# A change to a kernel

A Trainium2 kernel in raw Bass. Each change is traced through the code before it is run; then its result is given, and at the end why.

## The inputs

From the reference program:

~~~python
D_MODEL = 1024
BATCH = 1
SEQ = 256
DEPTH = 2
GRID_W = 64
CTX_LEN = 256
N_EVEN = (DEPTH + 1) // 2
N_ODD = DEPTH // 2
C_HYENA = D_MODEL // 2
C_NA = D_MODEL - C_HYENA
NA_HEAD_DIM = 32
NA_HEADS = C_NA // NA_HEAD_DIM
NA_WIN_R = 8
NA_WIN_C = 16
NA_QB = 16
NA_BAND = NA_QB + NA_WIN_C
HYENA_ORDER = 2
HYENA_SHORT = 3
HYENA_EMB = 33
HYENA_BANDS = (HYENA_EMB - 1) // 2
HYENA_FILTER_HID = 64
HYENA_FAST_DECAY = 0.3
HYENA_SLOW_DECAY = 1.5
HYENA_TARGET = 1e-2
F_GROUPS = 4
D_FF = 2816
N_EXPERTS = 8
TOP_K = 2
D_FF_EXPERT = 3584
N_MOD = 6
EPS = 1e-6
NEG_INF = -1e30
N_MIXERS = 2
N_RET = (DEPTH + 1) // 2
N_S5 = DEPTH // 2
RET_HEADS = 4
RET_DK = D_MODEL // RET_HEADS
RET_DV = 2 * RET_DK
RET_QK = RET_HEADS * RET_DK
RET_V = RET_HEADS * RET_DV
RET_PROJ = 2 * RET_QK + 2 * RET_V
RET_CHUNK = 128
ROPE_BASE = 10000.0
S5_GROUP = 16
S5_GROUPS = D_MODEL // S5_GROUP
S5_STATE = 64
DT_MIN = 1e-3
DT_MAX = 1e-1
CONV_W = 3
_drawn_inputs = setup_inputs
def setup_inputs(seed=0):
    out = dict(first_inputs(seed))
    for name, value in second_inputs(seed + 1).items():
        if name != "x":
            out[name + "_2"] = value
    return out
def setup_inputs(seed=0):
    import zlib
    import numpy as np
    out = dict(_drawn_inputs(seed))
    spreads = {}
    factors = {'hy_f_b1': 2.96,
     'hy_f_b2': 3.605,
     'na_rpb': 4.767,
     's5_lam_re_2': 64.0,
     's5_log_dt_2': 120.672,
     's5_b_re_2': 192.016,
     's5_b_im_2': 23.382,
     's5_c_re_2': 172.856,
     's5_c_im_2': 25.269,
     'ffn_conv_b_2': 5.171,
     'final_norm_g_2': 22.693,
     'hy_f_freq': 3.258,
     's5_lam_im_2': 5.511,
     'hy_short_b': 2.702,
     'b_router': 2.708}
    for name, (base, spread) in spreads.items():
        noise = np.random.default_rng([zlib.crc32(name.encode()), seed]).standard_normal(out[name].shape)
        drawn = base * np.exp(spread * noise) if base else spread * noise
        out[name] = __import__('jax').numpy.asarray(drawn.astype(out[name].dtype))
    for name, factor in factors.items():
        out[name] = (out[name] * factor).astype(out[name].dtype)
    return out
~~~

## The kernel

This version passes the check below. Parts that the changes do not touch are left out, as marked.

~~~python
import math
from contextlib import ExitStack
import numpy as np
import concourse.bass as bass
from concourse import mybir
F32 = mybir.dt.float32
F32R = mybir.dt.float32r
I32 = mybir.dt.int32
U32 = mybir.dt.uint32
ACT = mybir.ActivationFunctionType
ALU = mybir.AluOpType
AX = mybir.AxisListType
P = 128
D = 1024
KD = D // P
SEQ = 256
TT = SEQ // P
EPS = 1e-6
NEG = -1e30
BANK = 512
# ... lines 21 to 34 left out
EXPERTS = 8
FFE = 3584
RET_HEADS = 4
RET_DK = 256
# ... lines 39 to 42 left out
RING = 7
# ... lines 44 to 50 left out
class Chain:
    def __init__(self, eng, own):
        self.eng, self.own, self.n = eng, own, {}
    def step(self, ins, sem=None):
        sem = sem or self.own
        self.n[sem.name] = self.n.get(sem.name, 0) + 1
        ins.then_inc(sem, 1)
        return sem, self.n[sem.name]
    def link(self, ins, sem=None):
        self.eng.wait_ge(*self.step(ins, sem))
class LoopChain:
    def __init__(self, eng, own, rnd, per):
        self.eng, self.own, self.rnd, self.per, self.n = eng, own, rnd, per, 0
    def link(self, ins):
        self.n += 1
        ins.then_inc(self.own, 1)
        self.eng.wait_ge(self.own, self.rnd * self.per + self.n)
class Stream:
    def __init__(self, items, landed, done, earlier, done_earlier):
        self.items, self.landed, self.done = items, landed, done
        self.earlier, self.done_earlier = earlier, done_earlier
# ... lines 72 to 74 left out
    def need(self, pe, i):
        pe.wait_ge(self.landed[i % RING], 16 * (self.earlier[i % RING] + i // RING + 1))
    def wait_done(self, eng, i):
        eng.wait_ge(self.done, self.done_earlier + i + 1)
# ... lines 79 to 88 left out
MOE_CHUNKS = FFE // BANK
MOE_STEPS = MOE_CHUNKS + 2
# ... lines 91 to 97 left out
def build(nc, A, out):
    with ExitStack() as ctx:
# ... lines 100 to 102 left out
        def sem(name):
            if name not in sems:
                sems[name] = ctx.enter_context(nc.semaphore(name))
            return sems[name]
# ... lines 107 to 118 left out
        landed = [sem(f"landed{i}") for i in range(RING)]
        sa = Stream(items, landed, sem("tiles_done"), [0] * RING, 0)
        moe_first = len(items)
# ... lines 122 to 138 left out
        sbm = Stream(items, [sem(f"landed_b{i}") for i in range(RING)], sem("tiles_done"), [0] * RING, moe_first)
        ring = sb("ring", [P, RING, TILE])
        X = sb("X", [P, TT, D])
        H = sb("H", [P, TT, D])
# ... lines 143 to 149 left out
        ident = sb("ident", [P, P])
        ones = sb("ones", [P, P])
        vec = sb("vec", [P, 360])
        small = sb("small", [P, 160])
        small_i = sb("small_i", [P, 16], I32)
# ... lines 155 to 157 left out
        PS = [ctx.enter_context(nc.psum_tensor(f"bank{i}", [P, BANK], F32)) for i in range(8)]
        def at(off, *shape, parts=P):
            n = int(np.prod(shape))
            assert off + n <= ARENA
            v = arena[0:parts, off:off + n]
            names = "abcd"[:len(shape)]
            if len(shape) > 1:
                v = v.rearrange(f"p ({' '.join(names)}) -> p {' '.join(names)}",
                                **{k: s for k, s in zip(names[1:], shape[1:])})
            return v
        def slot(i):
            return ring[:, i % RING, :]
        def cols_of(i, k):
            return slot(i).rearrange("p (k n) -> p k n", k=k)
        def bank(i, a=None):
            return PS[i][:, :] if a is None else PS[i][:, :].rearrange("p (a b) -> p a b", a=a)
# ... lines 174 to 193 left out
        def ada_part(i):
            return AD[:, D * i:D * (i + 1)]
# ... lines 196 to 251 left out
        GB_LOADS = {n: i for i, n in enumerate(["hy", "ctx", "ffn", "four", "moe", "fin0", "fin1"])}
        RET_TILES = 2 * RET_HEADS
        HID_FFN, HID_CF = 0, [FF // 256, 2 * (FF // 256)]
        GAIN_USES = {"ffn": 2, "four": 3, "moe": 4, "fin0": 5, "fin1": 9}
# ... lines 256 to 262 stand in the diff
        NEXT = 2 * COLS
        CAND = 2 * E8
        SPLIT = 4
        HALF = TILE // 2
        WH = [parts(f"w_high{i}", arena_at, HALF * i, HALF) for i in range(SPLIT)]
# ... lines 268 to 286 stand in the diff
        MS = [hidden[:, BANK * i:BANK * (i + 1)] for i in range(2)]
        MSX = [hidden[:, D + P * i:D + P * (i + 1)] for i in range(2)]
        def in_ad(off, *shape):
            n = int(np.prod(shape))
            v = AD[:, 4 * D + off:4 * D + off + n]
            return v if len(shape) == 1 else v.rearrange("p (a b) -> p a b", b=shape[1])
        LG, M8, IDXF, MASK = (in_ad(TT * E8 * i, TT, E8) for i in range(4))
        IDX = in_ad(TT * E8 * 4, TT, E8).bitcast(U32)
# ... lines 295 to 301 stand in the diff
        EID_R = in_ad(720 + 2 * TT * NEXT, COLS)
        NT = len(moe_tiles)
        HALVES = 2 * NT
        tile_at = {t: i for i, t in enumerate(moe_tiles)}
        USED_FREE = SPLIT
# ... lines 307 to 328 stand in the diff
                src = A["moe_w2"][0].rearrange("e r n -> (e r) n")[bass.ds(e * FFE + (BANK * c + 256 * h), 256), :]
            else:
                src = A["moe_" + kind][0].rearrange("e r n -> (e r) n")[bass.ds(e * D + BANK * h, BANK), BANK * c:BANK * (c + 1)]
            j = moe_first + i
            act.dma_start(cols_of(j, 2 if kind == "w2" else 4), src.rearrange("(k p) n -> p k n", p=P)).then_inc(sa.landed[j % RING], 16)
        def moe_pool(pool, gain):
# ... lines 335 to 338 left out
            pool.dma_start(IOTA, A["t_iota"]).then_inc(sem("route_landed"), 16)
            pool.dma_start(BEFORE, A["t_before"]).then_inc(sem("route_landed"), 16)
            gain("fin0", A["final_g"])
        def moe_tensor(pe):
# ... lines 343 to 347 left out
            pe.wait_ge(sem("route_ready"), 2)
            pe.matmul(PS[1][:, 0:8], BEFORE, MASK[:, 0, :], start=True, stop=True)
            pe.matmul(PS[1][:, 8:16], BEFORE, MASK[:, 1, :], start=True, stop=False)
# ... lines 351 to 356 stand in the diff
                        mm = pe.matmul(PS[k // 4][:, P * (k % 4):P * (k % 4) + P], H[:, t, P * k:P * k + P], PM[:, t, :],
# ... lines 358 to 377 stand in the diff
                            first, last = c == 0 and q == 0, c == MOE_CHUNKS - 1 and q == 3
                        else:
                            high, low, k, n = XGH, XGL, 2 * q + m, 0
                            first, last = k == 0, k == KD - 1
# ... lines 382 to 386 left out
                    mm.then_inc(sem("w_used"), 1)
                def extra(kind, c, h, b):
                    w = cols_of(moe_first + tile_at[kind, c, h], 2 if kind == "w2" else 4)
                    for k in range(2 if kind == "w2" else 4):
                        for n in range(4):
                            if kind == "w2":
                                q = 2 * h + k
                                mm = pe.matmul(PS[b][32 * n:32 * n + 32, 0:SEQ], MHTX[c % 2][:, 32 * q:32 * q + 32], w[:, k, SEQ * n:SEQ * n + SEQ],
                                               start=c + q == 0, stop=c == MOE_CHUNKS - 1 and q == 3)
                            else:
                                mm = pe.matmul(PS[b][32 * n:32 * n + 32, 0:P], XGX[:, 4 * h + k, :], w[:, k, P * n:P * n + P],
                                               start=h + k == 0, stop=h == 1 and k == 3)
                    mm.then_inc(sem("tile_used"), 1)
                def tiles(kind, c, b, bx):
# ... lines 401 to 418 stand in the diff
                            pe.wait_ge(sem("moe_silu"), g * MOE_CHUNKS + c)
                        tiles("w1", c, 0, 1)
                    if c == MOE_CHUNKS:
                        pe.wait_ge(sem("moe_silu"), g * MOE_CHUNKS + MOE_CHUNKS)
                        pe.wait_ge(sem("pick_ready"), g + 2)
                        gather()
                    if 1 <= c <= MOE_CHUNKS:
# ... lines 426 to 468 stand in the diff
            act.wait_ge(sem("route_ready"), 1)
# ... lines 470 to 475 stand in the diff
            act.wait_ge(sem("route_ready"), 4)
            first = act.value_load(small_i[0:1, 0:1], min_val=0, max_val=EXPERTS - 1)
            sa.wait_done(act, moe_first - 1)
            for i in range(AHEAD):
# ... lines 480 to 529 stand in the diff
                        hidden_high(c)
                    if c == 1:
                        split("w3", c, 0, 2)
                        hidden_high(c)
                        split("w3", c, 2, 4)
                    elif c < MOE_CHUNKS:
# ... lines 536 to 542 stand in the diff
        def moe_vector(dve, ch):
            link = ch.link
            dve.wait_ge(sem("route_counted"), 1)
# ... lines 546 to 559 left out
            link(dve.tensor_tensor(out=PW[:, 4, :], in0=PW[:, 3, :], in1=PW[:, 1, :], op=ALU.mult))
            for t in range(TT):
                link(dve.tensor_scalar(GT1[:, t, :], OH[0][:, t, :], PW[:, 3, t:t + 1], None, ALU.mult))
# ... lines 563 to 574 stand in the diff
                link(dve.tensor_copy(GTX[h, :], ada_part(5)[h, SEQ * i:SEQ * i + SEQ]))
            dve.wait_ge(sem("route_counted"), 2)
            for t in range(TT):
                link(dve.scalar_tensor_tensor(out=SLOT[:, t, :], in0=PS[1][:, 8 * t:8 * t + 8], scalar=1.0, in1=MASK[:, t, :],
# ... lines 579 to 595 stand in the diff
            def by_round(dst, values):
                link(dve.tensor_tensor(out=AT_TMP, in0=AT_POS, in1=over(values, COLS), op=ALU.mult))
                link(dve.tensor_reduce(dst, AT_TMP, AX.X, ALU.add))
            by_round(EID_R, EXPV)
            link(dve.tensor_copy(small_i[:, 0:COLS], EID_R), sem("route_ready"))
            link(dve.tensor_copy(small_i[:, COLS:COLS + 2], ROUND_N[:, 0:2]), sem("route_ready"))
# ... lines 602 to 610 left out
            def pick(lk, col):
                for t in range(TT):
                    lk(dve.tensor_copy(CUR[:, t:t + 1], SLOT_R[:, t, col]))
                    lk(dve.tensor_copy(CUR[:, 2 + t:3 + t], GATE_R[:, t, col]))
                for t in range(TT):
# ... lines 616 to 621 stand in the diff
            def tokens_low():
                dve.tensor_tensor(out=XGL[:, 0:4, :], in0=bank(0, 4), in1=XGH[:, 0:4, :], op=ALU.subtract)
                dve.tensor_tensor(out=XGL[:, 4:8, :], in0=bank(1, 4), in1=XGH[:, 4:8, :], op=ALU.subtract).then_inc(sem("xg_low"), 1)
            pick(link, slice(0, 1))
            dve.wait_ge(sem("xg_high"), 1)
            tokens_low()
            def add_scattered():
                for t in range(TT):
                    for n in range(2):
                        x = X[:, t, BANK * n:BANK * n + BANK]
                        ins = dve.tensor_tensor(out=x, in0=x, in1=bank(4 + 2 * t + n), op=ALU.add)
                return ins
            def begin_round(g):
# ... lines 635 to 674 stand in the diff
                        if c == MOE_CHUNKS:
                            dve.wait_ge(sem("xg_high"), g + 2)
                            tokens_low()
                        if c <= MOE_CHUNKS:
                            hidden_low(c - 1)
                    if c == 1:
                        split("w3", c, 0, 2)
                        hidden_low(0)
                        split("w3", c, 2, 4)
                    elif c < MOE_CHUNKS:
# ... lines 685 to 700 stand in the diff
        RT = at(0, RET_HEADS, 384)
        RCOS, RSIN = at(1536, SEQ), at(1792, SEQ)
        RM = [at(2048 + 512 * i, 2, SEQ) for i in range(2)]
# ... lines 704 to 727 left out
        SV = at(17408, 2, SEQ)
        SW = [at(o, 2, SEQ) for o in (19136, 19648, 16384, 16896)]
# ... lines 730 to 735 left out
        def s5_table(eng, j):
# ... lines 737 to 742 left out
            if built:
                eng.wait_ge(done, 2 * built)
# ... lines 745 to 747 left out
            eng.tensor_tensor(out=tmp[1], in0=ca, in1=sb1, op=ALU.mult).then_inc(done, 1)
            eng.wait_ge(done, 2 * built + 1)
            eng.tensor_tensor(out=grid[0], in0=grid[0], in1=tmp[0], op=ALU.subtract)
            eng.tensor_tensor(out=grid[1], in0=grid[1], in1=tmp[1], op=ALU.add).then_inc(done, 1)
        def table_ready(eng, j):
            on_dve = sum(i in DVE_TABLES for i in range(j + 1))
            eng.wait_ge(sem("s5_table_p"), 2 * (j + 1 - on_dve))
            if on_dve:
                eng.wait_ge(sem("s5_table_d"), 2 * on_dve)
# ... lines 757 to 801 left out
        def ret_turn_evac(act, ch, h):
            for t in range(TT):
                act.wait_ge(sem("ret_turned"), 2 * h + t + 1)
                ch.step(act.activation(OTT[:, 4 * h:4 * h + 4, P * t:P * t + P], bank(4 + t, 4), ACT.Copy), sem("ott_ready"))
# ... lines 806 to 815 left out
        def s5_vector(dve, ch, tt, ts, stt, to_period, gain_of, scale_shift, turn_evac, ada_evac):
# ... lines 817 to 841 left out
            stt(CFI, CFI, -1.0, STMP, ALU.mult, ALU.subtract, sem("s5_c"))
            tt(CFR, SCR, along(fr, 32), ALU.mult)
            tt(STMP, SCI, along(fi, 32), ALU.mult)
            tt(CFR, CFR, STMP, ALU.subtract, sem("s5_c"))
# ... lines 846 to 851 left out
            for j in range(S5_TILES):
# ... lines 853 to 864 left out
                for s in range(2):
                    ins = dve.tensor_tensor_scan(SW[j % 4][:, s, :], mag[:, j:j + 1].to_broadcast([P, SEQ]), SV[:, s, :], 0.0,
                                                 ALU.mult, ALU.add)
                ins.then_inc(sem("s5_w"), 1)
# ... lines 869 to 883 left out
        def _(sp):
            def load(st, i, after=None):
                if i >= RING:
                    st.wait_done(sp, i - RING)
                name, src, k = st.items[i]
                sp.dma_start(slot(i).rearrange("p (k n) -> p k n", k=k),
                             src.rearrange("(k p) n -> p k n", p=P)).then_inc(st.landed[i % RING], 16)
# ... lines 891 to 920 left out
            sp.dma_start(out.rearrange("b (t p) d -> p (b t) d", p=P), H[:, :, :]).then_inc(sem("stored"), 16)
            sp.wait_ge(sem("stored"), 16)
        @block.gpsimd
        def _(pool):
# ... lines 925 to 927 left out
            pool.memset(ones[:, :], 1.0).then_inc(sem("pool_filled"), 1)
            pool.dma_start(ident[:, :], A["t_ident"]).then_inc(sem("ident_landed"), 16)
# ... lines 930 to 974 left out
        def _(pe):
# ... lines 976 to 1205 left out
            for f in range(KD):
                g, half = f // 2, f % 2
# ... lines 1208 to 1309 left out
            pe.wait_ge(sem("s5_gelu"), KD)
# ... lines 1311 to 1325 left out
        def _(act):
# ... lines 1327 to 1332 left out
            def mod_evac(g, first):
                act.wait_ge(sem("mod_spread"), g + 1)
                for j in range(2):
                    ch.step(act.activation(first[:, BANK * j:BANK * (j + 1)], bank(j), ACT.Copy), sem("mod_act"))
            def norm_stats(x, count=None, addition=None):
                ch.step(act.activation(ss[:, 2:3], eps, ACT.Sqrt))
                for t in range(TT):
                    if addition is not None and t == 0:
                        act.wait_ge(sem("x_part"), 3 * addition + 2)
                    elif count is not None:
                        act.wait_ge(sem("x_ready"), count)
                    ch.link(act.activation(H[:, t, :], x[:, t, :], ACT.Square, accum_out=ss[:, t:t + 1]))
                    ch.step(act.activation(std[:, t:t + 1], ss[:, t:t + 1], ACT.Sqrt, scale=1.0 / D, bias=eps), sem("norm_std"))
            def turn_evac(name, dst):
                i = TURN[name]
                for t in range(TT):
                    act.wait_ge(sem("norm_turned"), 4 * i + 2 * t + 1)
                    ch.step(act.activation(dst[:, 0:4, P * t:P * t + P], bank(2 * t, 4), ACT.Copy), sem("ht_act"))
            def ada_evac(a):
                for n in range(1, ADA_N, 2):
                    act.wait_ge(sem("ada_summed"), ADA_N * (a - 1) + n + 1)
                    ch.step(act.activation(AD[:, BANK * n:BANK * (n + 1)], bank(n % 4), ACT.Copy), sem("ada_odd"))
            def gated_ffn(st, up, hid_base, conv=None):
                base = st.first[up]
                for j in range(FF // 256):
# ... lines 1358 to 1361 left out
                    if conv is None:
                        ch.step(act.activation(SIL[j % 2], bank(b, 2), ACT.Silu), sem("silu_done"))
                    else:
# ... lines 1365 to 1369 left out
                        ch.step(act.activation(SIL[j % 2], GC[j % 2], ACT.Silu), sem("silu_done"))
# ... lines 1371 to 1379 left out
            ch.step(act.activation(csil, vec[:, 0:24], ACT.Silu), sem("c_silu"))
# ... lines 1381 to 1391 left out
            for i in range(4):
                act.wait_ge(sem("ks_done"), i + 1)
                ch.step(act.activation(KS[:, 0, i, :], bank(4 + i), ACT.Copy), sem("ks_ready"))
            turn_evac("hy", HT)
            for i in range(4, 8):
                act.wait_ge(sem("ks_done"), i + 1)
                ch.step(act.activation(KS[:, 1, i % 4, :], bank(i), ACT.Copy), sem("ks_ready"))
# ... lines 1399 to 1409 left out
            for j in range(2):
                sa.wait_done(act, base + j)
                for m in range(2):
                    src = PS[4 + j][:, SEQ * m:SEQ * m + SEQ].rearrange("p (r c) -> p r c", c=GRID_W)
                    dst = QT[:, 2 * j + m, :].rearrange("p (r c) -> p r c", c=GRID_W)[:, :, ::-1]
                    ins = act.activation(dst, src, ACT.Copy)
                ch.step(ins, sem("qkv_ready"))
            base = sa.first["k_in"]
            for j in range(2):
                sa.wait_done(act, base + j)
                for s, dst in enumerate((KT, KCT)):
                    ch.step(act.activation(dst[:, 2 * j:2 * j + 2, :], bank((6 if j == 0 else 0) + s, 2), ACT.Copy), sem("qkv_ready"))
            sa.wait_done(act, sa.first["v_in"] + 1)
            for s in range(4):
                ch.step(act.activation((V if s < 2 else VC)[:, s % 2, :], bank(2 + s), ACT.Copy), sem("qkv_ready"))
            for o in range(2):
                for t in range(TT):
                    act.wait_ge(sem("hy_turned"), 2 * o + t + 1)
                    ch.step(act.activation(VT[:, t, :], bank(t), ACT.Copy), sem("hy_vt"))
            def context_scores(it):
# ... lines 1430 to 1432 left out
                ch.step(act.activation(NS[it % 2][:, SEQ:2 * SEQ], PS[it % 2][:, SEQ:2 * SEQ], ACT.Copy, scale=HEAD_DIM ** -0.5), sem("na_ctx"))
# ... lines 1434 to 1447 left out
            for t in range(TT):
                act.wait_ge(sem("na_o_turned"), t + 1)
                for k in range(4):
                    src = PS[6 + t][:, P * k:P * k + P].rearrange("p (r c) -> p r c", c=GRID_W)
                    dst = YT[:, 4 + k, P * t:P * t + P].rearrange("p (r c) -> p r c", c=GRID_W)[:, :, ::-1]
                    ins = act.activation(dst, src, ACT.Copy)
# ... lines 1454 to 1785 left out
def shape_tables():
# ... lines 1787 to 1823 left out
    half = RET_DK // 2
# ... lines 1825 to 1877 left out
~~~

## The check

Each version is built for the chip and then run in the instruction-level simulator with its race detector on. The run must end, and the outputs must be finite and agree with the reference within bounds. A version can fail by a data race, a semaphore race, a deadlock, NaN or inf, wrong values, a read of memory that it has not written, or a refusal by the build. The simulator fills memory that was never written with NaN and refuses most reads of bytes that still belong to an earlier tile.

## Change 1, to the kernel above

~~~diff
--- before.py
+++ after.py
@@ -256,7 +256,7 @@
         def parts(name, at_byte, off, *shape):
             return nc.alloc_sbuf_tensor_at(name, [P, *shape], F32R, offset=at_byte + 4 * off)
         E8 = EXPERTS
-        WIDE, EXTRA = P, 32
+        NARROW, WIDE, EXTRA = 64, P, 32
         FULL = WIDE + EXTRA
         MAX_ROUNDS = E8 + SEQ * 2 // (FULL + 1)
         COLS = MAX_ROUNDS + 1
@@ -268,19 +268,21 @@
         WL = [parts(f"w_low{i}", arena_at, HALF * (SPLIT + i), HALF) for i in range(SPLIT)]
         MHTH = [parts(f"hidden_high{i}", arena_at, 8192 + 512 * i, 4, P) for i in range(2)]
         MHTL = [parts(f"hidden_low{i}", arena_at, 9216 + 512 * i, 4, P) for i in range(2)]
+        MHTN = [at(10240 + 256 * i, 2, P) for i in range(2)]
         MHTX = [at(10752 + P * i, P) for i in range(2)]
+        XGF = at(11008, KD, NARROW)
         XGX = at(11520, KD, EXTRA)
         XGH = parts("tokens_high", ad_at, 0, KD, P)
         XGL = parts("tokens_low", ad_at, D, KD, P)
         PM, PMX = at(11776, TT, P), at(12032, TT, EXTRA)
-        PGW, PGX = (at(12096 + 256 * i, TT, P) for i in range(2))
-        PGT = at(12864, SEQ)
+        PGW, PGN, PGX = (at(12096 + 256 * i, TT, P) for i in range(3))
+        PGT = at(12864, 2, SEQ)
         PGTX = at(13376, SEQ)
         YE, YEX = at(13632, D), at(14656, SEQ)
-        GTX = at(15424, SEQ)
+        GTN, GTX = at(14912, BANK), at(15424, SEQ)
         WR = at(15680, KD, EXPERTS)
         BR8 = at(15744, EXPERTS)
-        IOTA, IOTAX, BEFORE = (at(15752 + P * i, P) for i in range(3))
+        IOTA, IOTAN, IOTAX, BEFORE = (at(15752 + P * i, P) for i in range(4))
         CUR = at(16264, 4)
         PW = at(16268, 6, TT)
         hidden = HT[:, :, :].rearrange("p a b -> p (a b)")
@@ -295,7 +297,7 @@
         OH = [in_ad(TT * E8 * (5 + i), TT, E8) for i in range(2)]
         SLOT, GATE, GT1 = (in_ad(TT * E8 * (7 + i), TT, E8) for i in range(3))
         MSUM = in_ad(160, E8)
-        VALID, KIND1, KIND2, SUM1, SUM2, POS, EXPV, BYV = (in_ad(168 + CAND * i, CAND) for i in range(8))
+        VALID, KIND0, KIND1, SUM0, SUM1, POS, EXPV, BYV = (in_ad(168 + CAND * i, CAND) for i in range(8))
         ROUND_N = in_ad(328, 8)
         AT_POS, AT_TMP = in_ad(336, COLS, CAND), in_ad(336 + COLS * CAND, COLS, CAND)
         SLOT_R, GATE_R = in_ad(720, TT, NEXT), in_ad(720 + TT * NEXT, TT, NEXT)
@@ -307,22 +309,22 @@
         def half_of(kind, c, q):
             return 2 * tile_at[kind, c, 0] + q
         AHEAD = 4
-        def all_rounds(eng, body):
+        def all_rounds(eng, narrow, wide):
             eng.wait_ge(sem("route_ready"), 4)
-            n_wide = eng.value_load(small_i[0:1, COLS:COLS + 1], min_val=E8 - 3, max_val=E8 + 2)
-            n_extra = eng.value_load(small_i[0:1, COLS + 1:COLS + 2], min_val=1, max_val=3)
-            with eng.Fori(0, n_wide) as g:
-                body(g, None)
-            with eng.Fori(0, n_extra) as j:
-                body(n_wide + j, j)
-            return n_wide + n_extra
+            n_narrow = eng.value_load(small_i[0:1, COLS:COLS + 1], min_val=1, max_val=E8 - 1)
+            n_wide = eng.value_load(small_i[0:1, COLS + 1:COLS + 2], min_val=1, max_val=E8 - 1)
+            with eng.Fori(0, n_narrow) as g:
+                narrow(g)
+            with eng.Fori(0, n_wide) as j:
+                wide(n_narrow + j, j)
+            return n_narrow + n_wide
         def tile_landed(eng, g, i):
             j = moe_first + i
             eng.wait_ge(sa.landed[j % RING], g * (16 * NT // RING) + 16 * (j // RING + 1))
-        def tile_wait(eng, j, i):
-            eng.wait_ge(sem("tile_used"), j * NT + (i + 1))
-        def used_wait(eng, g, half):
-            eng.wait_ge(sem("w_used"), g * HALVES + (USED_FREE + half + 1))
+        def tile_wait(eng, g, i):
+            eng.wait_ge(sem("tile_used"), g * NT + (RING + i + 1))
+        def used_wait(eng, j, half):
+            eng.wait_ge(sem("w_used"), j * HALVES + (USED_FREE + half + 1))
         def moe_load(act, e, i):
             kind, c, h = moe_tiles[i]
             if kind == "w2":
@@ -351,6 +353,7 @@
             pe.matmul(PS[1][:, 8:16], ones[:, :], MASK[:, 0, :], start=False, stop=True)
             pe.matmul(PS[1][:, 16:24], ones[:, :], MSUM, start=True, stop=True).then_inc(sem("route_counted"), 1)
             pe.matmul(PS[4][:, 0:1], ident[:, :], ones[:, 0:1], start=True, stop=True).then_inc(sem("w_used"), USED_FREE)
+            pe.matmul(PS[4][:, 1:2], ident[:, :], ones[:, 0:1], start=True, stop=True).then_inc(sem("tile_used"), RING)
             def gather():
                 for k in range(KD):
                     for t in range(TT):
@@ -358,20 +361,81 @@
                                        start=t == 0, stop=t == TT - 1)
                 mm.then_inc(sem("gather_done"), 1)
             def turn_gates():
-                for t in range(TT):
-                    mm = pe.transpose(PS[3][:, P * t:P * t + P], PGW[:, t, :], ident[:, :])
+                for i, pg in enumerate((PGW, PGN)):
+                    for t in range(TT):
+                        mm = pe.transpose(PS[3][:, SEQ * i + P * t:SEQ * i + P * t + P], pg[:, t, :], ident[:, :])
                 mm.then_inc(sem("gate_turned"), 1)
             pe.wait_ge(sem("pick_ready"), 1)
             gather()
             turn_gates()
             for i in range(4):
-                mm = pe.matmul(bank(4 + i), PGT[:, 0:P], H[:, 0, 0:BANK], start=True, stop=True)
+                mm = pe.matmul(bank(4 + i), PGT[:, 0, 0:P], H[:, 0, 0:BANK], start=True, stop=True)
             mm.then_inc(sem("scattered"), 1)
-            def body(g, j):
+            def narrow(g):
+                pe.wait_ge(sem("xg_low"), g + 1)
+                for c in range(MOE_STEPS):
+                    if c < MOE_CHUNKS:
+                        if c >= 2:
+                            pe.wait_ge(sem("moe_silu"), g * MOE_CHUNKS + (c - 1))
+                        for h in range(2):
+                            i = tile_at["w1", c, h]
+                            tile_landed(pe, g, i)
+                            w = cols_of(moe_first + i, 4)
+                            for k in range(4):
+                                for n in range(2):
+                                    mm = pe.matmul(PS[c % 2][64 * n:64 * n + 64, 0:SEQ], XGF[:, 4 * h + k, :], w[:, k, SEQ * n:SEQ * n + SEQ],
+                                                   start=h + k == 0, stop=h == 1 and k == 3)
+                            mm.then_inc(sem("tile_used"), 1)
+                    if c == MOE_CHUNKS:
+                        pe.wait_ge(sem("moe_silu"), g * MOE_CHUNKS + MOE_CHUNKS)
+                        pe.wait_ge(sem("pick_ready"), g + 2)
+                        gather()
+                    if 1 <= c <= MOE_CHUNKS:
+                        if c == 1:
+                            pe.wait_ge(sem("x_added"), g + 1)
+                        else:
+                            pe.wait_ge(sem("hid_turned"), g * MOE_CHUNKS + (c - 1))
+                        pe.wait_ge(sem("moe_hid"), g * MOE_CHUNKS + c)
+                        for b in range(2):
+                            o = SEQ * ((c - 1) % 2) + P * b
+                            mm = pe.transpose(PS[7][:, o:o + P], MS[(c - 1) % 2][:, P * b:P * b + P], ident[:, :])
+                        mm.then_inc(sem("moe_turned"), 1)
+                    if c >= 2:
+                        pe.wait_ge(sem("hid_turned"), g * MOE_CHUNKS + (c - 1))
+                        for h in range(2):
+                            i = tile_at["w2", c - 2, h]
+                            tile_landed(pe, g, i)
+                            w = cols_of(moe_first + i, 2)
+                            for b in range(2):
+                                for n in range(2):
+                                    mm = pe.matmul(PS[4][64 * n:64 * n + 64, :], MHTN[c % 2][:, b, 64 * h:64 * h + 64], w[:, b, BANK * n:BANK * n + BANK],
+                                                   start=c == 2 and h + b == 0, stop=c == MOE_STEPS - 1 and h + b == 2)
+                            mm.then_inc(sem("tile_used"), 1)
+                    if c == MOE_STEPS - 1:
+                        turn_gates()
+                    if c < MOE_CHUNKS:
+                        if c == 1:
+                            pe.wait_ge(sem("pgt_ready"), g + 1)
+                        for h in range(2):
+                            i = tile_at["w3", c, h]
+                            tile_landed(pe, g, i)
+                            w = cols_of(moe_first + i, 4)
+                            for k in range(4):
+                                for n in range(2):
+                                    mm = pe.matmul(PS[2 + c % 2][64 * n:64 * n + 64, 0:SEQ], XGF[:, 4 * h + k, :], w[:, k, SEQ * n:SEQ * n + SEQ],
+                                                   start=h + k == 0, stop=h == 1 and k == 3)
+                            mm.then_inc(sem("tile_used"), 1)
+                pe.wait_ge(sem("ye_ready"), g + 1)
+                for t in range(TT):
+                    for n in range(2):
+                        mm = pe.matmul(bank(4 + 2 * t + n), PGT[64 * n:64 * n + 64, 1, P * t:P * t + P], YE[64 * n:64 * n + 64, 0:BANK],
+                                       start=True, stop=True)
+                mm.then_inc(sem("scattered"), 1)
+            def wide(g, j):
                 def product(kind, c, q, b):
                     half = half_of(kind, c, q)
                     w_high, w_low = WH[half % SPLIT], WL[half % SPLIT]
-                    pe.wait_ge(sem("w_lo"), g * HALVES + (half + 1))
+                    pe.wait_ge(sem("w_lo"), j * HALVES + (half + 1))
                     for m in range(2):
                         if kind == "w2":
                             high, low, k, n = MHTH[c % 2], MHTL[c % 2], q, m
@@ -401,18 +465,16 @@
                     for h in range(2):
                         product(kind, c, 2 * h, b)
                         product(kind, c, 2 * h + 1, b)
-                        if j is not None:
-                            extra(kind, c, h, bx)
+                        extra(kind, c, h, bx)
                 pe.wait_ge(sem("xg_low"), g + 1)
-                if j is not None:
-                    for k in range(KD):
-                        for t in range(TT):
-                            mm = pe.matmul(PS[1][:, 32 * k:32 * k + 32], H[:, t, P * k:P * k + P], PMX[:, t, :], start=t == 0, stop=t == TT - 1)
-                    mm.then_inc(sem("extra_gathered"), 1)
+                for k in range(KD):
                     for t in range(TT):
-                        mm = pe.transpose(PS[3][:, SEQ + P * t:SEQ + P * t + P], PGX[:, t, :], ident[:, :])
-                    mm.then_inc(sem("extra_gathered"), 1)
-                    pe.wait_ge(sem("extra_x"), j + 1)
+                        mm = pe.matmul(PS[1][:, 32 * k:32 * k + 32], H[:, t, P * k:P * k + P], PMX[:, t, :], start=t == 0, stop=t == TT - 1)
+                mm.then_inc(sem("extra_gathered"), 1)
+                for t in range(TT):
+                    mm = pe.transpose(PS[3][:, SEQ + P * t:SEQ + P * t + P], PGX[:, t, :], ident[:, :])
+                mm.then_inc(sem("extra_gathered"), 1)
+                pe.wait_ge(sem("extra_x"), j + 1)
                 for c in range(MOE_STEPS):
                     if c < MOE_CHUNKS:
                         if c:
@@ -426,43 +488,41 @@
                         if c == 1:
                             pe.wait_ge(sem("x_added"), g + 1)
                         else:
-                            pe.wait_ge(sem("hid_low"), g * MOE_CHUNKS + (c - 1))
+                            pe.wait_ge(sem("hid_low"), j * MOE_CHUNKS + (c - 1))
                         pe.wait_ge(sem("moe_hid"), g * MOE_CHUNKS + c)
-                        if j is not None:
-                            pe.transpose(PS[3][:, P:2 * P], MSX[(c - 1) % 2], ident[:, :])
+                        pe.transpose(PS[3][:, P:2 * P], MSX[(c - 1) % 2], ident[:, :])
                         for q in range(4):
                             mm = pe.transpose(PS[7][:, P * q:P * q + P], MS[(c - 1) % 2][:, P * q:P * q + P], ident[:, :])
                         mm.then_inc(sem("moe_turned"), 1)
                     if c >= 2:
                         if c == MOE_STEPS - 1:
-                            pe.wait_ge(sem("hid_low"), g * MOE_CHUNKS + MOE_CHUNKS)
+                            pe.wait_ge(sem("hid_low"), j * MOE_CHUNKS + MOE_CHUNKS)
                             turn_gates()
-                        pe.wait_ge(sem("hid_low"), g * MOE_CHUNKS + (c - 1))
+                        pe.wait_ge(sem("hid_low"), j * MOE_CHUNKS + (c - 1))
                         tiles("w2", c - 2, 4, 6)
                     if c < MOE_CHUNKS:
                         if c == 0:
                             pe.wait_ge(sem("pgt_ready"), g + 1)
-                        elif c == 1 and j is not None:
-                            pe.wait_ge(sem("hid_high"), g * MOE_CHUNKS + c)
+                        elif c == 1:
+                            pe.wait_ge(sem("hid_high"), j * MOE_CHUNKS + c)
                         tiles("w3", c, 2, 3)
                 pe.wait_ge(sem("ye_ready"), g + 1)
                 for t in range(TT):
                     for n in range(2):
-                        mm = pe.matmul(bank(4 + 2 * t + n), PGT[:, P * t:P * t + P], YE[:, BANK * n:BANK * n + BANK],
-                                       start=True, stop=j is None)
-                if j is not None:
-                    for odd in range(2):
-                        for t in range(TT):
-                            for n in range(2):
-                                r = 2 * n + (odd + t) % 2
-                                o = SEQ * (r % 2)
-                                mm = pe.matmul(PS[4 + 2 * t + n][:, o:o + SEQ], PGTX[32 * r:32 * r + 32, P * t:P * t + P], YEX[32 * r:32 * r + 32, :],
-                                               start=False, stop=odd == 1)
-                        if odd == 0:
-                            mm.then_inc(sem("half_scattered"), 1)
-                            pe.wait_ge(sem("half_scattered"), j + 1)
+                        mm = pe.matmul(bank(4 + 2 * t + n), PGT[:, 0, P * t:P * t + P], YE[:, BANK * n:BANK * n + BANK],
+                                       start=True, stop=False)
+                for odd in range(2):
+                    for t in range(TT):
+                        for n in range(2):
+                            r = 2 * n + (odd + t) % 2
+                            o = SEQ * (r % 2)
+                            mm = pe.matmul(PS[4 + 2 * t + n][:, o:o + SEQ], PGTX[32 * r:32 * r + 32, P * t:P * t + P], YEX[32 * r:32 * r + 32, :],
+                                           start=False, stop=odd == 1)
+                    if odd == 0:
+                        mm.then_inc(sem("half_scattered"), 1)
+                        pe.wait_ge(sem("half_scattered"), j + 1)
                 mm.then_inc(sem("scattered"), 1)
-            all_rounds(pe, body)
+            all_rounds(pe, narrow, wide)
             pe.matmul(PS[2][:, 0:1], ident[:, :], ones[:, 0:1], start=True, stop=True).then_inc(sem("moe_done"), 1)
             pe.wait_ge(sem("moe_added"), 1)
         def moe_scalar(act, ch):
@@ -470,6 +530,8 @@
             for t in range(TT):
                 ch.step(act.activation(PW[:, 1, t:t + 1], M8[:, t, 1:2], ACT.Exp, bias=PW[:, 0, t:t + 1]), sem("pair_exp"))
             def tokens_high():
+                for i in range(2):
+                    act.activation(XGF[:, 4 * i:4 * i + 4, :], bank(i, 4)[:, :, 0:NARROW], ACT.Copy)
                 for i in range(2):
                     ins = act.activation(XGH[:, 4 * i:4 * i + 4, :], bank(i, 4), ACT.Copy)
                 ins.then_inc(sem("xg_high"), 1)
@@ -480,50 +542,75 @@
                 moe_load(act, first, i)
             act.wait_ge(sem("gather_done"), 1)
             tokens_high()
-            def body(g, j):
-                now = act.value_load(small_i[0:1, bass.ds(g, 1)], min_val=0, max_val=EXPERTS - 1)
-                after = act.value_load(small_i[0:1, bass.ds(g + 1, 1)], min_val=0, max_val=EXPERTS - 1)
+            def experts_of(g):
+                return [act.value_load(small_i[0:1, bass.ds(g + i, 1)], min_val=0, max_val=EXPERTS - 1) for i in range(2)]
+            def load_ahead(g, now, after, i):
+                tile_wait(act, g, i + AHEAD - RING)
+                moe_load(act, now if i + AHEAD < NT else after, (i + AHEAD) % NT)
+            def narrow(g):
+                now, after = experts_of(g)
+                i = 0
+                for c in range(MOE_STEPS):
+                    until = tile_at["w1", c, 1] if c < MOE_CHUNKS else tile_at["w3", MOE_CHUNKS - 1, 1]
+                    while i <= until + RING - AHEAD:
+                        load_ahead(g, now, after, i)
+                        i += 1
+                    if c < MOE_CHUNKS:
+                        tile_wait(act, g, tile_at["w1", c, 1])
+                        if c >= 2:
+                            act.wait_ge(sem("moe_turned"), g * MOE_CHUNKS + (c - 1))
+                        act.activation(MS[c % 2][:, 0:SEQ], PS[c % 2][:, 0:SEQ], ACT.Silu).then_inc(sem("moe_silu"), 1)
+                    if c == MOE_CHUNKS:
+                        act.wait_ge(sem("gather_done"), g + 2)
+                        tokens_high()
+                    if 1 <= c <= MOE_CHUNKS:
+                        act.wait_ge(sem("moe_turned"), g * MOE_CHUNKS + c)
+                        if c >= 3:
+                            tile_wait(act, g, tile_at["w2", c - 3, 1])
+                        o = SEQ * ((c - 1) % 2)
+                        act.activation(MHTN[(c - 1) % 2], PS[7][:, o:o + SEQ].rearrange("p (b n) -> p b n", b=2), ACT.Copy)\
+                            .then_inc(sem("hid_turned"), 1)
+                while i < NT:
+                    load_ahead(g, now, after, i)
+                    i += 1
+            def wide(g, j):
+                now, after = experts_of(g)
                 def split(kind, c, first=0, last=4):
                     for q in range(first, last):
                         half = half_of(kind, c, q)
                         i = half // 2
                         if half % 2 == 0:
                             tile_landed(act, g, i)
-                        used_wait(act, g, half - SPLIT)
-                        if half % 2 == 0:
-                            moe_load(act, now if i + AHEAD < NT else after, (i + AHEAD) % NT)
+                            load_ahead(g, now, after, i)
+                        used_wait(act, j, half - SPLIT)
                         act.activation(WH[half % SPLIT][:, :], slot(moe_first + i)[:, HALF * (half % 2):HALF * (half % 2) + HALF], ACT.Copy)\
                             .then_inc(sem("w_high"), 1)
                 def silu(c):
                     if c < MOE_CHUNKS:
-                        used_wait(act, g, half_of("w1", c, 3))
+                        used_wait(act, j, half_of("w1", c, 3))
                         if c >= 2:
                             act.wait_ge(sem("moe_turned"), g * MOE_CHUNKS + (c - 1))
                         ins = act.activation(MS[c % 2], bank(0), ACT.Silu)
-                        if j is not None:
-                            tile_wait(act, j, tile_at["w1", c, 1])
-                            ins = act.activation(MSX[c % 2], PS[1][:, 0:P], ACT.Silu)
+                        tile_wait(act, g, tile_at["w1", c, 1])
+                        ins = act.activation(MSX[c % 2], PS[1][:, 0:P], ACT.Silu)
                         ins.then_inc(sem("moe_silu"), 1)
                 def hidden_high(c):
                     if 1 <= c <= MOE_CHUNKS:
                         act.wait_ge(sem("moe_turned"), g * MOE_CHUNKS + c)
                         if c >= 3:
-                            used_wait(act, g, half_of("w2", c - 3, 3))
-                            if j is not None:
-                                tile_wait(act, j, tile_at["w2", c - 3, 1])
-                        if j is not None:
-                            act.activation(MHTX[(c - 1) % 2], PS[3][:, P:2 * P], ACT.Copy)
+                            used_wait(act, j, half_of("w2", c - 3, 3))
+                            tile_wait(act, g, tile_at["w2", c - 3, 1])
+                        act.activation(MHTX[(c - 1) % 2], PS[3][:, P:2 * P], ACT.Copy)
                         act.activation(MHTH[(c - 1) % 2][:, :, :], bank(7, 4), ACT.Copy).then_inc(sem("hid_high"), 1)
-                if j is not None:
-                    act.wait_ge(sem("extra_gathered"), 2 * j + 1)
-                    act.activation(XGX, PS[1][:, 0:SEQ].rearrange("p (k n) -> p k n", k=KD), ACT.Copy).then_inc(sem("extra_x"), 1)
+                act.wait_ge(sem("extra_gathered"), 2 * j + 1)
+                act.activation(XGX, PS[1][:, 0:SEQ].rearrange("p (k n) -> p k n", k=KD), ACT.Copy).then_inc(sem("extra_x"), 1)
                 for c in range(MOE_STEPS):
                     if c < MOE_CHUNKS:
                         split("w1", c)
                     if c >= 2:
                         split("w2", c - 2)
                         if c == MOE_CHUNKS:
-                            used_wait(act, g, half_of("w3", MOE_CHUNKS - 1, 3))
+                            used_wait(act, j, half_of("w3", MOE_CHUNKS - 1, 3))
                             act.wait_ge(sem("gather_done"), g + 2)
                             tokens_high()
                         silu(c)
@@ -536,7 +623,7 @@
                         split("w3", c)
                     if c < 2:
                         silu(c)
-            rounds = all_rounds(act, body)
+            rounds = all_rounds(act, narrow, wide)
             for i in range(AHEAD):
                 tile_landed(act, rounds, i)
             act.activation(GT1[:, 0, :], M8[:, 0, :], ACT.Copy).then_inc(sem("ring_free"), 1)
@@ -563,12 +650,15 @@
                 link(dve.scalar_tensor_tensor(out=GATE[:, t, :], in0=OH[1][:, t, :],
                                               scalar=PW[:, 4, t:t + 1], in1=GT1[:, t, :], op0=ALU.mult, op1=ALU.add))
             link(dve.memset(VALID, 1.0))
-            link(dve.memset(KIND2, 0.0))
+            link(dve.memset(KIND0, 0.0))
             link(dve.memset(PGT, 0.0))
             link(dve.memset(GATE_R[:, :, COLS:NEXT], 0.0))
             link(dve.memset(SLOT_R[:, :, COLS:NEXT], -1.0))
             for i in range(2):
                 link(dve.tensor_copy(EXPV[:, E8 * i:E8 * i + E8], IOTA[:, 0:E8]))
+                link(dve.tensor_copy(IOTAN[:, NARROW * i:NARROW * i + NARROW], IOTA[:, 0:NARROW]))
+                h = slice(64 * i, 64 * i + 64)
+                link(dve.tensor_copy(GTN[h, :], ada_part(5)[h, BANK * i:BANK * i + BANK]))
             for i in range(4):
                 link(dve.tensor_scalar(IOTAX[:, EXTRA * i:EXTRA * i + EXTRA], IOTA[:, 0:EXTRA], float(WIDE), None, ALU.add))
                 h = slice(32 * i, 32 * i + 32)
@@ -579,17 +669,17 @@
                                               op0=ALU.add, op1=ALU.mult))
             count = PS[1][:, 16:24]
             link(dve.tensor_scalar(VALID[:, E8:CAND], count, FULL + 0.5, None, ALU.is_gt))
-            link(dve.tensor_scalar(KIND2[:, 0:E8], count, WIDE + 0.5, None, ALU.is_gt))
-            link(dve.tensor_tensor(out=KIND1, in0=VALID, in1=KIND2, op=ALU.subtract))
-            for total, kind in ((SUM1, KIND1), (SUM2, KIND2)):
+            link(dve.tensor_scalar(KIND0[:, 0:E8], count, NARROW + 0.5, None, ALU.is_lt))
+            link(dve.tensor_tensor(out=KIND1, in0=VALID, in1=KIND0, op=ALU.subtract))
+            for total, kind in ((SUM0, KIND0), (SUM1, KIND1)):
                 link(dve.tensor_tensor_scan(total, ones[:, 0:CAND], kind, 0.0, ALU.mult, ALU.add))
             last = slice(CAND - 1, CAND)
-            n1, n2 = SUM1[:, last], SUM2[:, last]
-            link(dve.tensor_scalar(ROUND_N[:, 1:2], n2, 1.0, None, ALU.max))
-            link(dve.tensor_tensor(out=ROUND_N[:, 2:3], in0=n1, in1=n2, op=ALU.add))
+            n0, n1 = SUM0[:, last], SUM1[:, last]
+            link(dve.tensor_scalar(ROUND_N[:, 1:2], n1, 1.0, None, ALU.max))
+            link(dve.tensor_tensor(out=ROUND_N[:, 2:3], in0=n0, in1=n1, op=ALU.add))
             link(dve.tensor_tensor(out=ROUND_N[:, 0:1], in0=ROUND_N[:, 2:3], in1=ROUND_N[:, 1:2], op=ALU.subtract))
-            link(dve.tensor_tensor(out=POS, in0=SUM1, in1=KIND1, op=ALU.mult))
-            link(dve.scalar_tensor_tensor(out=BYV, in0=SUM2, scalar=n1, in1=KIND2, op0=ALU.add, op1=ALU.mult))
+            link(dve.tensor_tensor(out=POS, in0=SUM0, in1=KIND0, op=ALU.mult))
+            link(dve.scalar_tensor_tensor(out=BYV, in0=SUM1, scalar=n0, in1=KIND1, op0=ALU.add, op1=ALU.mult))
             link(dve.tensor_tensor(out=POS, in0=POS, in1=BYV, op=ALU.add))
             link(dve.tensor_scalar(POS, POS, -1.0, None, ALU.add))
             link(dve.tensor_tensor(out=AT_POS, in0=over(POS, COLS), in1=along(IOTA[:, 0:COLS], CAND), op=ALU.is_equal))
@@ -616,6 +706,7 @@
                     where, gate = CUR[:, t:t + 1], CUR[:, 2 + t:3 + t]
                     dve.tensor_scalar(PMX[:, t, :], IOTAX[:, 0:EXTRA], where, None, ALU.is_equal)
                     dve.tensor_scalar(PGW[:, t, :], IOTA, where, gate, ALU.is_equal, ALU.mult)
+                    dve.tensor_scalar(PGN[:, t, :], IOTAN, where, gate, ALU.is_equal, ALU.mult)
                     dve.tensor_scalar(PGX[:, t, :], IOTAX, where, gate, ALU.is_equal, ALU.mult)
                     ins = dve.tensor_scalar(PM[:, t, :], IOTA, where, None, ALU.is_equal)
                 ins.then_inc(sem("pick_ready"), 1)
@@ -635,40 +726,52 @@
                 dve.wait_ge(sem("scattered"), g + 1)
                 add_scattered().then_inc(sem("x_added"), 1)
                 dve.wait_ge(sem("gate_turned"), g + 1)
-                dve.tensor_copy(PGT, PS[3][:, 0:SEQ]).then_inc(sem("pgt_ready"), 1)
+                dve.tensor_copy(PGT, bank(3, 2)).then_inc(sem("pgt_ready"), 1)
             def next_pick(g):
                 lc = LoopChain(dve, sem("moe_chain"), g, PICK_LINKS)
                 dve.wait_ge(sem("gate_turned"), g + 1)
                 pick(lc.link, bass.ds(g + 1, 1))
-            def body(g, j):
+            def narrow(g):
+                begin_round(g)
+                for c in range(MOE_CHUNKS):
+                    tile_wait(dve, g, tile_at["w3", c, 1])
+                    dve.wait_ge(sem("moe_silu"), g * MOE_CHUNKS + (c + 1))
+                    m = MS[c % 2][:, 0:SEQ]
+                    dve.tensor_tensor(out=m, in0=m, in1=PS[2 + c % 2][:, 0:SEQ], op=ALU.mult).then_inc(sem("moe_hid"), 1)
+                    if c == 3:
+                        next_pick(g)
+                dve.wait_ge(sem("xg_high"), g + 2)
+                tokens_low()
+                tile_wait(dve, g, NT - 1)
+                dve.tensor_tensor(out=YE[:, 0:BANK], in0=bank(4), in1=GTN, op=ALU.mult).then_inc(sem("ye_ready"), 1)
+                dve.wait_ge(sem("x_added"), g + 1)
+            def wide(g, j):
                 def split(kind, c, first=0, last=4):
                     for q in range(first, last):
                         half = half_of(kind, c, q)
                         i = moe_first + half // 2
-                        dve.wait_ge(sem("w_high"), g * HALVES + (half + 1))
+                        dve.wait_ge(sem("w_high"), j * HALVES + (half + 1))
                         dve.tensor_tensor(out=WL[half % SPLIT][:, :], in0=slot(i)[:, HALF * (half % 2):HALF * (half % 2) + HALF],
                                           in1=WH[half % SPLIT][:, :], op=ALU.subtract).then_inc(sem("w_lo"), 1)
                 def hidden_low(c):
-                    dve.wait_ge(sem("hid_high"), g * MOE_CHUNKS + (c + 1))
+                    dve.wait_ge(sem("hid_high"), j * MOE_CHUNKS + (c + 1))
                     dve.tensor_tensor(out=MHTL[c % 2][:, :, :], in0=bank(7, 4), in1=MHTH[c % 2][:, :, :], op=ALU.subtract)\
                         .then_inc(sem("hid_low"), 1)
-                if j is not None:
-                    dve.wait_ge(sem("extra_gathered"), 2 * j + 2)
-                    dve.tensor_copy(PGTX, PS[3][:, SEQ:2 * SEQ])
+                dve.wait_ge(sem("extra_gathered"), 2 * j + 2)
+                dve.tensor_copy(PGTX, PS[3][:, SEQ:2 * SEQ])
                 for c in range(MOE_STEPS):
                     if c < MOE_CHUNKS:
                         split("w1", c)
                     if c == 0:
                         begin_round(g)
                     if 1 <= c <= MOE_CHUNKS:
-                        used_wait(dve, g, half_of("w3", c - 1, 3))
+                        used_wait(dve, j, half_of("w3", c - 1, 3))
                         dve.wait_ge(sem("moe_silu"), g * MOE_CHUNKS + c)
                         m = MS[(c - 1) % 2]
                         ins = dve.tensor_tensor(out=m, in0=m, in1=bank(2), op=ALU.mult)
-                        if j is not None:
-                            tile_wait(dve, j, tile_at["w3", c - 1, 1])
-                            m = MSX[(c - 1) % 2]
-                            ins = dve.tensor_tensor(out=m, in0=m, in1=PS[3][:, 0:P], op=ALU.mult)
+                        tile_wait(dve, g, tile_at["w3", c - 1, 1])
+                        m = MSX[(c - 1) % 2]
+                        ins = dve.tensor_tensor(out=m, in0=m, in1=PS[3][:, 0:P], op=ALU.mult)
                         ins.then_inc(sem("moe_hid"), 1)
                     if c >= 2:
                         split("w2", c - 2)
@@ -685,16 +788,15 @@
                         split("w3", c)
                     if c == 3:
                         next_pick(g)
-                used_wait(dve, g, HALVES - 1)
+                used_wait(dve, j, HALVES - 1)
                 for n in range(2):
                     c = slice(BANK * n, BANK * n + BANK)
                     ins = dve.tensor_tensor(out=YE[:, c], in0=bank(4 + n), in1=ada_part(5)[:, c], op=ALU.mult)
-                if j is not None:
-                    tile_wait(dve, j, NT - 1)
-                    ins = dve.tensor_tensor(out=YEX, in0=PS[6][:, 0:SEQ], in1=GTX, op=ALU.mult)
+                tile_wait(dve, g, NT - 1)
+                ins = dve.tensor_tensor(out=YEX, in0=PS[6][:, 0:SEQ], in1=GTX, op=ALU.mult)
                 ins.then_inc(sem("ye_ready"), 1)
                 dve.wait_ge(sem("x_added"), g + 1)
-            all_rounds(dve, body)
+            all_rounds(dve, narrow, wide)
             dve.wait_ge(sem("moe_done"), 1)
             add_scattered().then_inc(sem("moe_added"), 1)
             dve.wait_ge(sem("moe_added"), 1)
~~~

### Trace

1. The hunks, in order.
   - Constants: `NARROW = 64`.
   - Arena: adds `MHTN` 10240, `XGF` 11008, `PGN` inside 12096.., `GTN` 14912 and `IOTAN` 15880. `PGT` becomes `2, SEQ`; `IOTAX` and `BEFORE` shift up by 128.
   - Routing names: `KIND0/KIND1`, `SUM0/SUM1`.
   - `all_rounds` runs a `narrow` loop, then a `wide` loop. `tile_wait` counts by g with `RING` added; `used_wait` counts by j.
   - PE: seeds `tile_used` with 7, `turn_gates` fills all of bank 3, a narrow body is added, and the wide body always has extras.
   - ACT: `XGF` in `tokens_high`, `load_ahead`, a narrow body, and w_* and hid_* waits by j.
   - DVE: `IOTAN`, `GTN`, kind computation, `PGN` pick, `PGT` copy from `bank(3, 2)`, a narrow body.

2. Arena, in elements.
   - `MHTL` ends at 9216+1024 = 10240, where `MHTN` runs 2×256 to 10752. `MHTX` ends at 11008, and `XGF` 8×64 ends at 11520, where `XGX` starts.
   - `PGX` is 12608–12864, `PGT` 12864–13376, `PGTX` to 13632.
   - `YEX` ends at 14912, and `GTN` 512 ends at 15424, where `GTX` starts.
   - The four iota buffers cover 15752–16264, and `CUR` starts at 16264.

   Nothing overlaps. Which earlier phase last held 16136–16264 is in left-out lines.

3. Round counts. `min_val=1` on n_narrow: could it be 0? That needs every expert above 64, so at least 8×65 = 520 assignments, but 256 tokens × 2 give 512. With n1 = 0, n_wide = 1 and n_narrow = 7. For n1, seven experts at 65 (455) leave 57, too few for a second pass, which needs 161; six at 65 with one raised to 161 (486) gives 7 again. The maximum of 7 holds. With n0 = 8 the eighth small expert runs wide, which also fits 64 rows.

4. Positions. `POS` is SUM0·KIND0 plus (SUM1+n0)·KIND1, minus 1: narrow experts first, then wide, and invalid candidates at −1. `KIND0` is memset whole, then its first 8 columns are written, each step linked. `KIND1` and both sums are written before they are read.

5. Narrow arithmetic. w1: lhsT `XGF[:, 4h+k, :]` is [128,64], rhs [128,256], output at partitions 64n. So partition 64n+token holds hidden column 256n+x. Transposing block b puts hidden 256n+128b+p at column 64n+token. The w2 tile h holds rows 256h+128b+p and uses `MHTN[..][:, b, 64h:64h+64]`; n = h matches. `stop` needs `h + b == 2`, reached at h = b = 1.

6. PSUM flags. The two outputs at 64n lie in different quadrants, and the Trainium skill (PSUM page) states that `first_mm` clears only the quadrants written, so one n does not clear the other. PS[4] stays open over steps 2 to 8; in those steps PE writes only banks 0–3 and 7 besides it. This holds.

7. Narrow scatter: K = 64 operands both start at partition 64n. Do two row tiles meet in a bank? Output is `bank(4 + 2 * t + n)`, so row tile 0 takes banks 4 and 6, row tile 1 takes 5 and 7. Earlier PE writes to those banks precede `ye_ready`. No pair meets.

8. `tile_used`. With 7 chunks and 9 steps, tiles number w1 0:(0,1), w3 0:(2,3), w1 1:(4,5), w3 1:(6,7), w1 2:(8,9), w2 0:(10,11) … w3 6:(36,37), w2 5:(38,39), w2 6:(40,41). The list construction is left out, but this is the use order in both bodies. Each body adds 42, so g·42+7+i+1 is consistent. g = 0, i = 0: load 4 waits for 5, seeded with 7. In general load i+4 waits for tile i−3, which used the same slot modulo 7.

9. In wide, is slot i−3 also free of ACT and DVE reads? `extra` increments after both `product` calls, which wait `w_lo`, itself after `w_high`. Both reads are covered. The later `used_wait` on half 2i−4 (tile i−2) already needed PE past tile i−3 (for the first two tiles of the first wide round the `extra_gathered` wait does), so `load_ahead` adds no new dependency.

10. Narrow ACT deadlock. c = 0: until = 1, i runs 0..4, the last waiting for tile 1 with tiles up to 8 issued. PE w1 0 needs `xg_low` and tiles 0 and 1, which were issued before the round. c = 6: until = 33, i to 36, tiles issued to 40. c = 7: until = 37, i to 40, waiting for tile 37; PE step 6 needs `hid_turned` 5 and `moe_hid` 6, both fed by earlier ACT steps. PE step 7 needs `moe_silu` 7, given at ACT step 6, and `pick_ready` from DVE c = 3. Finally i = 41 waits for tile 38. No cycle appears.

11. Buffer reuse.
    - Banks 0/1: chunk c waits `moe_silu` c−1, which covers chunk c−2; the gather waits for 7.
    - MS: silu c waits `moe_turned` c−1.
    - MHTN: chunk c−1 waits tile w2 c−3.
    - Bank 7: PE waits `hid_turned` c−1 before the next transpose, and `x_added` at c = 1.
    - Banks 2/3: w3 c follows `moe_hid` c, which covers chunk c−1.

    XGF is rewritten after `gather_done` g+2, and that gather follows w3 6 on PE; the skill's TensorE page says MATMULs complete in program order.

12. Bank 3. Narrow w3 1 waits `pgt_ready`. `turn_gates` at c = 8 follows `hid_turned` 7, so every DVE product is finished. In wide, PE transposes `PGX` into columns 256–511 over the `PGN` result. Does that spoil `PGT`? `begin_round` then copies the `PGX` transpose into `PGT[:, 1]`, but wide reads only `PGT[:, 0]`. PE's next bank 3 write in that round follows `pgt_ready` or, for w3, the same wait, so the copy is not met by a write.

13. `PGN`, `PGX`, `PMX` rewriting: `next_pick` waits `gate_turned` g+1; wide DVE also waited `extra_gathered` 2j+2. `GTN` is linked before `route_ready`; `IOTAN` before the first pick.

14. Phase change. w_*, hid_high, hid_low, extra_* are raised only in wide and counted by j; hid_turned only in narrow, which runs first, by g. silu, hid, turned, gather, pick, xg, x_added, ye and pgt rise in both and use g. The landed count g·96 fits 42/7 = 6 loads per slot per round, in both bodies.

15. Legality. New PSUM reads are one-input on DVE or ACT with fp32; no GpSimd touches them. `XGF` is written by ACT before the `XGH` copies whose last raises `xg_high`; ACT is strict FIFO, and PE then waits `xg_low`.

16. No fault was found. The riskiest new access is the whole-bank `tensor_copy(PGT, bank(3, 2))`, closed by `gate_turned` before it and the `pgt_ready` waits after. What remains uncertain is left-out arena lifetimes and unseen waits. The forecast is that the version passes.

Verdict before the run: it passes the check (chance of passing: 83 in 100).

### Result

The version passed the check. It also gave the right result on a Trainium2 chip.

## Why change 1 passed

A near version failed with a data race:

~~~text
PsumBankConflict: PSUM bank conflict (core 0): PE WRITE(bank7) and the earlier Activation READ(bank7) both use PSUM bank 7, partitions 0-31, and nothing orders them: the earlier instruction is Activation instruction #243 and engine PE is only synchronized with Activation instructions through #242.
Prior Instruction I-7611 : ACT Activation wait:S[moe_turned]>=R[Activation_tmp_7608] out=[dt.float32@arena_set+10240:[[22528, 128], [1, 256]]] in=[dt.float32@bank7_set:[[512, 128], [1, 256]], 0, 1, 0] func=ActivationFunctionType.Copy  update:S[hid_turned]++1
[cut]
~~~

From that version to this one:

~~~diff
--- before.py
+++ after.py
@@ -394,4 +394,6 @@
                         if c == 1:
                             pe.wait_ge(sem("x_added"), g + 1)
+                        else:
+                            pe.wait_ge(sem("hid_turned"), g * MOE_CHUNKS + (c - 1))
                         pe.wait_ge(sem("moe_hid"), g * MOE_CHUNKS + c)
                         for b in range(2):
~~~

The place most easily broken is bank 7 in the narrow body. PE transposes chunk c-1 into columns `SEQ * ((c - 1) % 2)` while ACT copies the previous chunk from the other half of the same bank. Disjoint columns do not help: by the Trainium skill's PSUM page, two engines collide per bank and 32-partition quadrant, not per address.

`moe_hid` alone does not order the pair. ACT's step c-1 issues `silu` of chunk c-1 first, then the `MHTN` copy of chunk c-2. At c = 2, `moe_hid` 2 needs nothing of ACT later than that `silu`; the copy of chunk 0 may still be reading. The body's other wait on `hid_turned`, under `if c >= 2`, stands after the transposes, too late for them.

The near version lacked the `else` with `pe.wait_ge(sem("hid_turned"), g * MOE_CHUNKS + (c - 1))`. Its message shows this: the ACT copy into arena+10240 (`MHTN[0]`), from offset 0 of bank 7, is unordered with a PE write of bank 7, and PE knows ACT only through #242, likely the `silu` before it. The copy reads an even chunk, so likely chunk 0 against chunk 1's transpose; the PE columns are not printed. The added wait requires that copy's own increment first. At c = 1, `x_added` and the previous round's `hid_turned` 7 cover the bank.

The trace in hindsight. The forecast was right. Step 11 decided it: "Bank 7: PE waits `hid_turned` c−1 before the next transpose" is the line the near version lacked. Step 16 then named the bank 3 copy as riskiest; the near run shows bank 7.

Step 14, "w_*, ... are raised only in wide", is false for `w_used`: PE seeds it with `USED_FREE` = 4 before the rounds, and `used_wait` adds 4 to match. Step 10, "waiting for tile 1 with tiles up to 8 issued": `load_ahead` waits before loading, so only tiles up to 7 are issued then. Step 15, "one-input": the DVE products take two tensors, one from PSUM. Step 1 lists "hid_* waits by j" under ACT, but ACT waits on neither `hid_high` nor `hid_low`; the waits by j on `hid_high` and `hid_low` are in PE and DVE.

Steps 2 and 8 rested on left-out lines (arena lifetimes, `moe_tiles`). The pass shows no fault from either in the run made.

To carry over. When a new loop double-buffers within one PSUM bank by columns, check that the writer waits for the other engine's read of the other half, not just for an instruction before that read, since collisions go by bank and quadrant.
